# A change to a kernel

A Trainium2 kernel in raw Bass. Each change is traced through the code before it is run; then its result is given, and at the end why.

## The inputs

From the reference program:

~~~python
D_MODEL = 1024
BATCH = 1
SEQ = 512
DEPTH = 2
D_MIX = D_MODEL
A_WIDTH = D_MIX // 2
B_WIDTH = D_MIX - A_WIDTH
A_HEADS = 4
A_HEAD_DIM = A_WIDTH // A_HEADS
CHUNK = 128
B_HEADS = 4
B_VAL_DIM = B_WIDTH // B_HEADS
B_KEY_DIM = B_VAL_DIM // 2
QK_WIDTH = B_HEADS * B_KEY_DIM
GATE_RANK = 16
GATE_NORMALIZER = 16.0
N_IN = 2 * A_WIDTH + 2 * QK_WIDTH + 2 * B_WIDTH + 2 * GATE_RANK
D_FF = 2816
CONV_WIDTH = 3
EPS = 1e-6
kernel_name = "hybrid_gmlp_gla_convffn_encoder"
_drawn_inputs = setup_inputs
def setup_inputs(seed: int = 0) -> dict:
    key = jax.random.key(seed)
    ks = jax.random.split(key, 20)
    f32 = jnp.float32
    nrm = lambda k, shape, scale: jax.random.normal(k, shape, f32) * scale
    return {
        "x": nrm(ks[0], (BATCH, SEQ, D_MODEL), 1.0),
        "g_mix": 1.0 + nrm(ks[1], (DEPTH, D_MODEL), 0.02),
        "w_in": nrm(ks[2], (DEPTH, D_MODEL, N_IN), D_MODEL ** -0.5),
        "w_s": nrm(ks[3], (DEPTH, A_HEADS, CHUNK, CHUNK), CHUNK ** -0.5),
        "b_s": 1.0 + nrm(ks[4], (DEPTH, A_HEADS, CHUNK), 0.1),
        "ln_g": 1.0 + nrm(ks[5], (DEPTH, A_HEADS, A_HEAD_DIM), 0.02),
        "ln_b": nrm(ks[6], (DEPTH, A_HEADS, A_HEAD_DIM), 0.02),
        "w_gate_f": nrm(ks[7], (DEPTH, GATE_RANK, QK_WIDTH), GATE_RANK ** -0.5),
        "b_gate_f": nrm(ks[8], (DEPTH, QK_WIDTH), 0.1),
        "w_gate_b": nrm(ks[9], (DEPTH, GATE_RANK, QK_WIDTH), GATE_RANK ** -0.5),
        "b_gate_b": nrm(ks[10], (DEPTH, QK_WIDTH), 0.1),
        "g_gla": 1.0 + nrm(ks[11], (DEPTH, B_HEADS, B_VAL_DIM), 0.02),
        "w_out": nrm(ks[12], (DEPTH, D_MIX, D_MODEL), D_MIX ** -0.5),
        "g_ffn": 1.0 + nrm(ks[13], (DEPTH, D_MODEL), 0.02),
        "w_up": nrm(ks[14], (DEPTH, D_MODEL, 2 * D_FF), D_MODEL ** -0.5),
        "conv_w": nrm(ks[15], (DEPTH, CONV_WIDTH, 2 * D_FF), CONV_WIDTH ** -0.5),
        "conv_b": nrm(ks[16], (DEPTH, 2 * D_FF), 0.02),
        "w_down": nrm(ks[17], (DEPTH, D_FF, D_MODEL), D_FF ** -0.5),
        "g_final": 1.0 + nrm(ks[18], (D_MODEL,), 0.02),
    }
def setup_inputs(seed=0):
    import zlib
    import numpy as np
    out = dict(_drawn_inputs(seed))
    spreads = {}
    factors = {'ln_g': 4.7,
     'ln_b': 4.745,
     'b_gate_f': 3.6,
     'b_gate_b': 3.343,
     'g_gla': 5.315,
     'g_ffn': 2.988,
     'conv_b': 3.093,
     'g_final': 2.906}
    for name, (base, spread) in spreads.items():
        noise = np.random.default_rng([zlib.crc32(name.encode()), seed]).standard_normal(out[name].shape)
        drawn = base * np.exp(spread * noise) if base else spread * noise
        out[name] = __import__('jax').numpy.asarray(drawn.astype(out[name].dtype))
    for name, factor in factors.items():
        out[name] = (out[name] * factor).astype(out[name].dtype)
    return out
~~~

## The kernel

This version passes the check below. Parts that the changes do not touch are left out, as marked.

~~~python
from contextlib import ExitStack
import concourse.bass as bass
from concourse import mybir
F32 = mybir.dt.float32
F32R = mybir.dt.float32r
U32 = mybir.dt.uint32
ALU = mybir.AluOpType
AXIS = mybir.AxisListType
ACT = mybir.ActivationFunctionType
P = 128
D, S, DEPTH = 1024, 512, 2
KT = D // P
# ... lines 13 to 18 left out
LAST_TILES = FT - FULL_PARTS * KT
EPS = 1e-6
RING = 4
SLAB = KT * P
N_K, N_Q, N_VB, N_VA, N_U, N_G, N_OUT = 0, 2, 4, 8, 12, 16, 20
N_FFN = N_OUT + KT
PART = 3 * KT
N_LAST = N_FFN + FULL_PARTS * PART
NS = N_LAST + 2 * LAST_TILES + KT
assert NS % RING == 0 and N_FFN % RING == 0 and N_LAST % RING == 0 and LAST_TILES % 2 == 0
HALVES = (slice(0, S // 2), slice(S // 2, S))
H = S // 2
KP = KT // 2
# ... lines 32 to 43 left out
X_GROUPS = ((0,), (1,), (2,), (3,), (4, 5), (6, 7))
W_PARTS = (slice(0, 2 * P), slice(2 * P, 4 * P), slice(4 * P, SLAB))
def encoder(nc, xT, slabs, rank_w, gate_w, gate_b, spatial_w, spatial_b, ln_gb, gains, gla_gain, conv, consts, outT):
    with ExitStack() as ctx:
        def sb(name, shape, dt=F32):
            return ctx.enter_context(nc.sbuf_tensor(name, shape, dt))
        def sem(name):
            return ctx.enter_context(nc.semaphore(name))
# ... lines 52 to 71 left out
        sum_s2 = sb("sum_s2", [P, SLAB])
# ... lines 73 to 76 left out
        RW = KT * 2 * RANK
# ... lines 78 to 101 left out
        ident, after = (consts_sb[:, i * P:(i + 1) * P] for i in range(2))
# ... lines 103 to 119 left out
        sum_s4, sum_s1 = mixer_sb[:, 0:SLAB], mixer_sb[:, SLAB:2 * SLAB]
        second_raw = {1: slot(4, 2), 3: slot(6, 2)}
        t_raw, even_copy = slot(20, 2), slot(22)[:, 0:H]
        acc = [ctx.enter_context(nc.psum_tensor(f"acc{i}", [P, S], F32)) for i in range(RING)]
# ... lines 124 to 126 left out
        gated = [y[1], y[3]]
# ... lines 128 to 141 left out
        def rank_of(L):
            raw = rank_raw[:, bass.ds(L * RW, RW)].rearrange("p (k r) -> p k r", k=KT)
# ... lines 144 to 147 left out
        raw_part = [[sem(f"raw_part{j}_{part}") for part in range(2)] for j in range(2)]
# ... lines 149 to 152 left out
        raw_loaded = [sem(f"raw_loaded{i}") for i in range(RING)]
        second_loaded = {j: sem(f"second_loaded{j}") for j in (1, 3)}
        hi_done, lo_done = sem("hi_done"), sem("lo_done")
        group_used = sem("group_used")
        acc_ready = sem("acc_ready")
# ... lines 158 to 189 left out
        feat_hi_done, feat_ready = sem("feat_hi_done"), sem("feat_ready")
        x_done = sem("x_done")
        y_ready, centre_done, taps_done = sem("y_ready"), sem("centre_done"), sem("taps_done")
        silu_done, gated_done = sem("silu_done"), sem("gated_done")
# ... lines 194 to 196 left out
        hi_sum, lo_sum = sem("hi_sum"), sem("lo_sum")
        sum_done, sum_done_pool = sem("sum_done"), sem("sum_done_pool")
        unit_done, unit_added = sem("unit_done"), sem("unit_added")
        even_copied, t2_done, t_done = sem("even_copied"), sem("t2_done"), sem("t_done")
        t_hi_done, t_ready = sem("t_hi_done"), sem("t_ready")
        waits_passed = sem("waits_passed")
        NF = KT + FT
        NX = 4 * KT
        NY = 2 * FT
        def on_its_own(eng):
            eng.sem_inc(waits_passed, 1)
        def raw(j):
            return w_raw[:, j * SLAB:(j + 1) * SLAB]
        def raw_of(g, j):
            return second_raw[j] if g and j in second_raw else raw(j)
        def quads_at(L, part):
            return L * FULL_PARTS + part, part * PART + (N_FFN + 2 * KT)
        def load_x(eng, g):
            first, n = X_GROUPS[g][0], len(X_GROUPS[g])
# ... lines 216 to 220 left out
        def _(sp):
            def load_slab(L, q, j):
                sp.wait_ge(lo_done, L * NS + q * RING + (j + 1))
                sp.dma_start(w_raw[:, j * SLAB:(j + 1) * SLAB],
                             slabs[bass.ds(L * NS + q * RING + j, 1), :, :].rearrange("o p n -> (o p) n")
                             ).then_inc(raw_loaded[j], 16)
            def load_part(j, part):
                w = W_PARTS[part]
                sp.dma_start(w_raw[:, j * SLAB + w.start:j * SLAB + w.stop],
                             slabs[j:j + 1, :, w].rearrange("o p n -> (o p) n")
                             ).then_inc(raw_part[j][part] if part < 2 else raw_loaded[j], 16)
# ... lines 232 to 239 left out
            load_x(sp, 5)
            sp.dma_start(rank_raw[:, 0:DEPTH * RW], rank_w).then_inc(rank_loaded, 16)
            load_slab(0, 0, 2)
            load_slab(0, 0, 3)
            with sp.Fori(0, DEPTH) as L:
                with sp.If(L > 0):
                    for j in range(RING):
                        load_slab(L, 0, j)
                with sp.If(L < 1):
                    sp.dma_start(consts_sb[:, :], consts).then_inc(vec_loaded, 16)
                    sp.dma_start(gla_sb[:, :], gla_gain).then_inc(vec_loaded, 16)
                    sp.dma_start(conv_sb[:, :], conv).then_inc(vec_loaded, 16)
                    sp.dma_start(gate_b_sb[:, :], gate_b).then_inc(vec_loaded, 16)
                for dst, src in (
                        (gate_sb[:, :], gate_w[bass.ds(L, 1), :, :].rearrange("o p n -> (o p) n")),
                        (spatial_sb[:, :], spatial_w[bass.ds(L, 1), :, :].rearrange("o p n -> (o p) n")),
                        (spatial_b_sb[:, :], spatial_b[bass.ds(L, 1), :].broadcast_to([P, HEADS * P])),
                        (ln_sb[:, :], ln_gb[bass.ds(L, 1), :].broadcast_to([P, 2 * HEADS * P]))):
                    sp.dma_start(dst, src).then_inc(par_loaded, 16)
                def load_groups(first, end):
                    with sp.Fori(first, end) as q:
                        for j in range(RING):
                            load_slab(L, q, j)
                def load_second_quad(part):
                    m, slab = quads_at(L, part)
                    n = L * NS + slab + RING
                    def load(j, done):
                        sp.dma_start(raw_of(1, j), slabs[bass.ds(n + j, 1), :, :].rearrange("o p n -> (o p) n")
# ... lines 268 to 281 stand in the diff
                    load_groups(before, second)
                    load_second_quad(part)
                    before = second + 1
                load_groups(before, NS // RING)
            def store(half, first, n):
                w = HALVES[half]
                sp.wait_ge(final_done, half * KT + first + n)
                sp.dma_start(outT[first * P:(first + n) * P, w].rearrange("(k p) s -> p k s", p=P),
                             slot(12 + first, n).rearrange("p (k s) -> p k s", k=n)[:, :, w]
                             ).then_inc(out_stored, 16)
            stores = [(0, m, 2) for m in range(0, KT, 2)] + [(1, 0, 2), (1, 2, 2), (1, 4, 2), (1, 6, 1), (1, 7, 1)]
            for half, first, n in stores:
                store(half, first, n)
            sp.wait_ge(out_stored, 16 * len(stores))
        @block.gpsimd
        def _(pool):
            pool.memset(ones, 1.0).then_inc(ones_set, 1)
            pool.memset(eps[:, :], EPS).then_inc(lo_done, RING)
            for j, part in ((0, 0), (1, 0), (0, 1), (1, 1), (0, 2), (1, 2)):
# ... lines 301 to 303 left out
                else:
                    pool.wait_ge(hi_done, j + 1)
                pool.tensor_tensor(w_lo[:, w], w_raw[:, w], w_hi[:, w].bitcast(F32),
                                   ALU.subtract).then_inc(lo_part[j] if part < 2 else lo_done, 1)
            pool.wait_ge(xg_ready, KT)
            for j in (2, 3):
                w = slice(j * SLAB, (j + 1) * SLAB)
                pool.wait_ge(hi_done, j + 1)
                pool.tensor_tensor(w_lo[:, w], w_raw[:, w], w_hi[:, w].bitcast(F32),
                                   ALU.subtract).then_inc(lo_done, 1)
            def low_slabs(L, first, end):
                with pool.Fori(L * (NS // RING) + first // RING, L * (NS // RING) + end // RING) as q:
                    for j in range(RING):
                        pool.wait_ge(hi_done, q * RING + (j + 1))
                        low(j, raw(j)).then_inc(lo_done, 1)
            def low(slot_of, source):
                w = slice(slot_of * SLAB, (slot_of + 1) * SLAB)
                return pool.tensor_tensor(w_lo[:, w], source, w_hi[:, w].bitcast(F32), ALU.subtract)
            def low_quads(L, part):
                m, slab = quads_at(L, part)
                n = L * NS + slab
                pool.wait_ge(hi_sum, 6 * m + 1)
                low(0, raw(0)).then_inc(lo_sum, 1)
# ... lines 327 to 363 stand in the diff
                    low_slabs(L, before, N_FFN + part * PART + 2 * KT)
                    low_quads(L, part)
                    before = N_FFN + (part + 1) * PART
                low_slabs(L, before, NS)
        @block.scalar
        def _(act):
            def split_hi(j):
                w = slice(j * SLAB, (j + 1) * SLAB)
                act.activation(w_hi[:, w], w_raw[:, w], ACT.Copy).then_inc(hi_done, 1)
            def split_after(L, n):
                act.wait_ge(raw_loaded[n % RING], 16 * (L * (NS // RING)) + 16 * (n // RING + 2))
                split_hi(n % RING)
            def gain_hi(m, r):
                act.activation(xg_hi[:, bass.ds(m * S, S)], x[:, bass.ds(m * S, S)], ACT.Copy,
# ... lines 378 to 380 left out
            def emit(m, j, r, x_count, final_norm_after):
                act.wait_ge(*x_count)
                on_its_own(act)
# ... lines 384 to 386 left out
                on_its_own(act)
# ... lines 388 to 391 left out
            def root(name, done, count, r_ap, scale, n):
                act.wait_ge(side_ready, count)
                act.activation(r_ap, side(name)[:, 0:n], ACT.Sqrt, bias=eps[:, 0:1], scale=scale).then_inc(done, 1)
# ... lines 395 to 399 left out
            def rank_hi(L):
                act.activation(rank_part(0), rank_of(L), ACT.Copy).then_inc(rank_hi_done, 1)
# ... lines 402 to 406 left out
            def split_part(j, part):
# ... lines 408 to 410 left out
                else:
                    act.wait_ge(raw_loaded[j], 16)
                act.activation(w_hi[:, w], w_raw[:, w],
                               ACT.Copy).then_inc(hi_part[j] if part < 2 else hi_done, 1)
# ... lines 415 to 434 left out
            act.wait_ge(raw_loaded[2], 16)
# ... lines 436 to 438 left out
            act.wait_ge(raw_loaded[3], 16)
            split_hi(3)
            with act.Fori(0, DEPTH) as L:
                def acc_at(n):
                    act.wait_ge(acc_ready, L * NS + n)
# ... lines 444 to 469 left out
                for t in range(4):
# ... lines 471 to 478 left out
                    act.activation(total[:, t * CH:(t + 1) * CH],
                                   cum[:, :].rearrange("p (c i) -> p c i", c=CH)[:, :, edge],
                                   ACT.Copy, scale=1.0 / 16).then_inc(total_done, 1)
# ... lines 482 to 491 left out
                for t in range(CH):
# ... lines 493 to 495 left out
                    act.activation(vb[t], acc[t][:, :], ACT.Copy, scale=rstd[:, t:t + 1]).then_inc(vb_done, 1)
# ... lines 497 to 508 left out
                def copy_score(h):
                    act.wait_ge(scored[h % 2], L * 4 + (2 * (h // 2) + 1))
                    act.activation(A[h], side(f"score_f{h}")[:, :], ACT.Copy).then_inc(score_copied, 1)
# ... lines 512 to 544 left out
                def hi_of(count, src, k):
                    act.wait_ge(*count)
                    act.activation(featT(True, k), src, ACT.Copy).then_inc(feat_hi_done, 1)
# ... lines 548 to 570 left out
                with act.Fori(0, KT // RING) as q:
                    for j in range(RING):
                        m = q * RING + j
                        act.wait_ge(acc_ready, L * NS + q * RING + (N_OUT + j + 1))
                        act.wait_ge(raw_loaded[j], 16 * (L * (NS // RING)) + 16 * q + 16 * (N_OUT // RING + 2))
# ... lines 576 to 578 left out
                def up_quad(slab, tile, feat):
                    for b in range(2):
                        f = L * FT + tile + b
                        for v in range(2):
# ... lines 583 to 589 left out
                            act.wait_ge(raw_loaded[j], 16 * (L * (NS // RING)) + 4 * slab + 32)
# ... lines 591 to 594 left out
                        act.wait_ge(gated_done, f + 1)
                        on_its_own(act)
                        act.activation(feat(b), gated[b], ACT.Copy).then_inc(feat_hi_done, 1)
                def raw_at(j, slab):
                    act.wait_ge(raw_loaded[j], 16 * (L * (NS // RING)) + 4 * slab + 16)
                def unit_hi(slot_of, source, done):
                    act.activation(w_hi[:, slot_of * SLAB:(slot_of + 1) * SLAB], source, ACT.Copy).then_inc(done, 1)
                def up_pair(slab, tile, stage, even, odd, t_of, down=None):
                    f = L * FT + tile
                    def centre(b, v):
# ... lines 605 to 607 left out
                        on_its_own(act)
# ... lines 609 to 617 left out
                    if down is not None:
                        m, first = down
                    centre(0, 0)
                    if down is None:
                        next_hi(0)
                    else:
                        raw_at(0, first)
                        unit_hi(0, raw(0), hi_sum)
                    silu(0)
                    centre(0, 1)
# ... lines 628 to 647 stand in the diff
                        next_hi(3)
                    else:
                        act.wait_ge(acc_ready, L * NS + slab + RING)
# ... lines 651 to 689 stand in the diff
                    act.wait_ge(unit_done, 14 * m + 13)
                    raw_at(1, slab + 2 * RING)
                    split_hi(1)
                    act.wait_ge(unit_done, 14 * m + 14)
                    raw_at(2, slab + 2 * RING)
                    split_hi(2)
                    raw_at(3, slab + 2 * RING)
                    split_hi(3)
                def last_down(slab, m, next_first):
                    j = m % RING
                    act.wait_ge(acc_ready, L * NS + slab + (m + 1))
                    with act.If(L * NS + (slab + m + RING) < DEPTH * NS):
                        act.wait_ge(raw_loaded[j], 16 * (L * (NS // RING)) + 4 * slab + 16 * (m // RING) + 32)
                        split_hi(j)
                    emit(m, j, L * 2 + 2, (x_done, L * NX + (m + NX - KT + 1 + RING)), not next_first)
                with act.Fori(0, FULL_PARTS) as part:
                    def stage_of(k, down=None):
                        hi, at = (feat_hi, feat2_hi)[k // 2], (k % 2) * 2 * S
                        up_pair(part * PART + (N_FFN + k * RING), part * KT + 2 * k,
                                L * (FULL_PARTS * KP) + part * KP + k,
                                lambda a: hi[:, at + a:at + a + H], hi[:, at + S:at + 2 * S],
                                t_hi[:, k * 3 * H:(k + 1) * 3 * H], down)
# ... lines 712 to 714 left out
                    stage_of(3, quads_at(L, part))
# ... lines 716 to 744 left out
        def _(dve):
            def gain_lo(m, r):
                w = bass.ds(m * S, S)
                dve.wait_ge(xg_hi_done, r * KT + m + 1)
                dve.scalar_tensor_tensor(out=xg_lo[:, w], in0=x[:, w], scalar=gains_sb[:, bass.ds(r * KT + m, 1)],
                                         in1=xg_hi[:, w].bitcast(F32), op0=ALU.mult,
                                         op1=ALU.subtract).then_inc(xg_ready, 1)
            def add_square(m, r, buffer):
# ... lines 753 to 755 left out
                else:
                    dve.wait_ge(ssq_added, r * KT + m)
                    dve.tensor_tensor(ssq_part if m < KT - 1 else ssq[:, :], ssq_part, sq[buffer],
                                      ALU.add).then_inc(ssq_added, 1)
# ... lines 760 to 765 left out
            def rank_lo(L):
                dve.wait_ge(rank_hi_done, L + 1)
                dve.tensor_tensor(rank_part(1), rank_of(L), rank_part(0).bitcast(F32),
                                  ALU.subtract).then_inc(rank_lo_done, 1)
            dve.sem_inc(x_done, RING)
# ... lines 771 to 785 left out
            with dve.Fori(0, DEPTH) as L:
                def acc_at(n):
                    dve.wait_ge(acc_ready, L * NS + n)
# ... lines 789 to 798 left out
                for t in range(2):
                    acc_at(N_K + t + 1)
                    dve.tensor_tensor(kT[t], acc[t][:, :], rstdT[:, :], ALU.mult).then_inc(kT_done, 1)
# ... lines 802 to 810 left out
                for t in range(4):
                    dve.wait_ge(softplus_done, L * 12 + (8 + t + 1))
                    dve.wait_ge(negative_done, L * 4 + (t + 1))
                    for c in range(CH):
                        first, last = c * P, (c + 1) * P - 1
                        w = slice(first, last + 1) if t < 2 else slice(last, first - 1 if c else None, -1)
                        dve.tensor_tensor_scan(side(f"z{t}")[:, w], side(f"z{t}")[:, w], softplus[t][:, w], 0.0,
                                               ALU.add, ALU.subtract).then_inc(cum_done, 1)
# ... lines 819 to 853 left out
                def scale_u(h):
                    acc_at(N_U + h + 1)
                    dve.tensor_tensor(u[:, h * S:(h + 1) * S], acc[h][:, :], rstdT[:, :], ALU.mult).then_inc(u_lin, 1)
# ... lines 857 to 864 left out
                def layernorm(t):
                    for h in range(HEADS):
                        i = t * HEADS + h
                        vi = va[:, i * P:(i + 1) * P]
                        dve.tensor_scalar(vi, vi, mv[:, i * 2:i * 2 + 1], ln_rstd[:, i:i + 1],
                                          ALU.subtract, ALU.mult).then_inc(vhat_done, 1)
# ... lines 871 to 874 left out
                    dve.tensor_tensor(vt, vt, ln_sb[:, S:2 * S], ALU.add).then_inc(vn_done, 1)
                def sum_o(h):
                    dve.wait_ge(osq_done, L * 4 + (h + 1))
                    dve.tensor_reduce(o_sum[:, h * CH:(h + 1) * CH], osq[h].rearrange("p (c e) -> p c e", c=CH),
                                      AXIS.X, ALU.add).then_inc(o_sum_done, 1)
# ... lines 880 to 909 left out
                def scale_g(h):
                    acc_at(N_G + h + 1)
                    dve.tensor_tensor(g[h], acc[h][:, :], rstdT[:, :], ALU.mult).then_inc(g_lin, 1)
                def mix(h):
                    side_wait(f"mix{h}")
                    dve.tensor_tensor(mt[h].rearrange("p (c i) -> p c i", c=CH),
                                      side(f"mix{h}")[:, :].rearrange("p (c i) -> p c i", c=CH),
                                      spatial_b_sb[:, h * P:(h + 1) * P].unsqueeze(1).broadcast_to([P, CH, P]),
                                      ALU.add).then_inc(mixed, 1)
# ... lines 919 to 921 left out
                def lo_of(src, k):
                    dve.wait_ge(feat_hi_done, L * NF + (k + 1))
                    dve.tensor_tensor(featT(False, k), src, featT(True, k).bitcast(F32),
                                      ALU.subtract).then_inc(feat_ready, 1)
# ... lines 926 to 951 left out
                def add_to_x(n, m, j):
                    dve.wait_ge(acc_ready, n + 1)
                    dve.tensor_tensor(x[:, bass.ds(m * S, S)], x[:, bass.ds(m * S, S)], acc[j][:, :],
                                      ALU.add).then_inc(x_done, 1)
# ... lines 956 to 962 left out
                def up_quad(slab, tile, feat, feat_lo_of):
                    def low_part(b):
                        dve.wait_ge(feat_hi_done, L * NF + tile + (b + KT + 1))
                        dve.tensor_tensor(feat_lo_of(b), gated[b], feat(b).bitcast(F32),
                                          ALU.subtract).then_inc(feat_ready, 1)
                    for b in range(2):
                        f = L * FT + tile + b
                        for v in range(2):
                            j = 2 * b + v
                            coef = (f * 2 + v) * 4
                            dve.wait_ge(acc_ready, L * NS + slab + (j + 1))
                            dve.tensor_tensor(y[j], acc[j][:, :], rstdT[:, :],
# ... lines 975 to 979 left out
                            for tap, to, of in ((0, z[j][:, 1:S], y[j][:, 0:S - 1]),
                                                (2, z[j][:, 0:S - 1], y[j][:, 1:S])):
                                dve.scalar_tensor_tensor(out=to, in0=of,
                                                         scalar=conv_sb[:, bass.ds(coef + tap, 1)], in1=to,
                                                         op0=ALU.mult, op1=ALU.add).then_inc(taps_done, 1)
                                dve.wait_ge(taps_done, f * 4 + (2 * v + tap // 2 + 1))
                        dve.wait_ge(silu_done, f + 1)
                        dve.tensor_tensor(gated[b], silu_of[b], z[2 * b + 1], ALU.mult).then_inc(gated_done, 1)
                    low_part(1)
                def pair_parts(k):
                    hi, lo = (feat_hi, feat2_hi)[k // 2], (feat_lo, feat2_lo)[k // 2]
                    at = (k % 2) * 2 * S
                    return (lambda a, n: hi[:, at + a:at + a + n]), (lambda a, n: lo[:, at + a:at + a + n])
                def odd_low(part, k):
                    hi, lo = pair_parts(k)
                    t_at = slice(k * 3 * H, (k + 1) * 3 * H)
                    stage = L * (FULL_PARTS * KP) + part * KP + k
                    dve.wait_ge(feat_hi_done, L * NF + part * KT + (KT + 2 * k + 2))
                    dve.tensor_tensor(lo(S, S), gated[1], hi(S, S).bitcast(F32), ALU.subtract).then_inc(feat_ready, 1)
# ... lines 999 to 1011 stand in the diff
                    def taps(b, v):
                        j = 2 * b + v
                        coef = ((f + b) * 2 + v) * 4
                        dve.wait_ge(centre_done, (f + b) * 2 + v + 1)
                        dve.wait_ge(y_ready, (f + b) * 2 + v + 1)
                        for tap, to, of in ((0, z[j][:, 1:S], y[j][:, 0:S - 1]),
                                            (2, z[j][:, 0:S - 1], y[j][:, 1:S])):
                            dve.scalar_tensor_tensor(out=to, in0=of,
                                                     scalar=conv_sb[:, bass.ds(coef + tap, 1)], in1=to,
                                                     op0=ALU.mult, op1=ALU.add).then_inc(taps_done, 1)
                            dve.wait_ge(taps_done, (f + b) * 4 + (2 * v + tap // 2 + 1))
                    def gate(b):
                        dve.wait_ge(silu_done, f + b + 1)
                        dve.tensor_tensor(gated[b], silu_of[b], z[2 * b + 1], ALU.mult).then_inc(gated_done, 1)
                    scale(0)
                    if k:
                        odd_low(part, k - 1)
                    taps(0, 0)
# ... lines 1030 to 1039 stand in the diff
                                      ALU.subtract).then_inc(feat_ready, 1)
                    dve.wait_ge(even_copied, stage + 1)
                    dve.tensor_tensor(t1, gated[0][:, H:S], even_copy, ALU.subtract).then_inc(t_done, 1)
                    taps(1, 0)
                    dve.wait_ge(t_hi_done, stage * 2 + 1)
# ... lines 1045 to 1051 stand in the diff
                    dve.tensor_tensor(t2, gated[1][:, H:S], t1, ALU.subtract).then_inc(t2_done, 1)
# ... lines 1053 to 1092 stand in the diff
                    add_unit(0, 1, 0, 2, units + 7, x_done)
                    add_unit(1, 0, 0, 3, units + 8, unit_added)
                    add_unit(1, 1, 1, 1, units + 9, unit_added)
                    add_unit(1, 0, 1, 3, units + 10, unit_added)
                    add_unit(1, 0, 0, 2, units + 11, x_done, added + 4)
                    add_unit(1, 1, 1, 3, units + 12, x_done, added + 5)
                    add_unit(1, 0, 1, 1, units + 13, x_done, added + 6)
                    add_unit(1, 1, 0, 3, units + 14, x_done)
                with dve.Fori(0, FULL_PARTS) as part:
                    for k in range(KP):
# ... lines 1103 to 1107 left out
                def last_down(m):
                    add_to_x(L * NS + (m + N_LAST + 2 * LAST_TILES), m, m % RING)
# ... lines 1110 to 1121 left out
            def add_half(half, m):
# ... lines 1123 to 1125 left out
                dve.tensor_tensor(x_half, x_half, half_bank(half, m)[:, w], ALU.add).then_inc(x_half_done, 1)
            def add_square_half(half, m):
# ... lines 1128 to 1133 left out
                dve.tensor_tensor(total_sq[:, w], ssq_part[:, w], sq[m % 2][:, w], ALU.add).then_inc(ssq_half_done, 1)
# ... lines 1135 to 1165 left out
        def _(pe):
# ... lines 1167 to 1178 left out
            def project(j, source, blocks=KT, ready=None):
# ... lines 1180 to 1183 left out
                last.then_inc(acc_ready, 1)
            def project_pair(source, blocks, ready):
                early = blocks - 2
                for k, j in ([(k, j) for j in range(2) for k in range(early)]
# ... lines 1188 to 1191 left out
                    if k == blocks - 1:
                        last.then_inc(acc_ready, 1)
# ... lines 1194 to 1207 left out
            for L in range(DEPTH):
                def slab_wait(n):
                    pe.wait_ge(lo_done, L * NS + (n + 1 + RING))
                for tiles in ((0, 1), (2, 3), (4, 5), (6,), (7,)):
                    part = min(tiles[0] // 2, 2)
                    for k in tiles:
                        for j in range(2):
                            if k == 0:
                                pe.wait_ge(x_done, L * NX + (j + 1))
                            if k == 0:
                                pe.wait_ge(hi_part[j], 1)
                                if L > 0:
                                    pe.wait_ge(hi_done, L * NS + (j + 1))
                            if k == 2:
                                pe.wait_ge(hi_part[j], 2)
                            if k == 4:
                                pe.wait_ge(hi_done, L * NS + (j + 1))
# ... lines 1225 to 1229 left out
                    for j in range(2):
# ... lines 1231 to 1240 left out
                        if tiles[-1] == KT - 1:
                            last.then_inc(acc_ready, 1)
# ... lines 1243 to 1389 left out
                with pe.Fori(0, KT // RING) as q:
                    for j in (1, 2, 3):
                        pe.wait_ge(lo_done, L * NS + q * RING + (N_OUT + j + 1 + RING))
                        pe.wait_ge(g_lin, L * 4 + (j + 1))
                        pe.wait_ge(x_done, L * NX + q * (j + 1) + RING)
# ... lines 1395 to 1398 left out
                def up_first(slab, x_before, with_scale):
                    for j in range(RING):
                        slab_wait(slab + j)
                        pe.wait_ge(x_done, L * NX + (x_before + RING + (j + 1 if with_scale or j != 1 else 3) + RING))
# ... lines 1403 to 1407 left out
                def up_rest(slab, y_before, quads):
                    with pe.Fori(1, quads) as q:
                        for j in range(RING):
                            pe.wait_ge(lo_done, L * NS + q * RING + (slab + j + 1 + RING))
                            pe.wait_ge(y_ready, L * NY + q * RING + (y_before + j + 1 - RING))
                            project(j, xg)
                def down_tile(j, q, slab, x_before, y_before, blocks, feats):
                    pe.wait_ge(lo_done, L * NS + q * RING + (slab + j + 1 + RING))
                    pe.wait_ge(y_ready, L * NY + (y_before + j + 1))
                    pe.wait_ge(x_done, L * NX + q * (j + 1) + (x_before + RING))
# ... lines 1418 to 1421 left out
                def unit(bank, slot_of, pairs, moving, first):
                    for k in pairs:
                        for r in range(2):
                            a = slot_of * SLAB + r * (SLAB // 2) + k * P
                            xh, xl = moving(k)
                            out = acc[bank][:, r * H:(r + 1) * H]
                            pe.matmul(out, w_hi[:, a:a + P], xh, start=(first and k == 0 and r == 0), stop=False,
                                      skip_group_check=True)
                            pe.matmul(out, w_hi[:, a:a + P], xl, start=False, stop=False, skip_group_check=True)
                            last = pe.matmul(out, w_lo[:, a:a + P], xh, start=False, stop=(k == KP - 1),
                                             skip_group_check=True)
                    return last
                def part_of(odd, half):
                    def moving(k):
                        w = slice(half * H, (half + 1) * H)
                        return tuple(featT(hi, 2 * k + odd)[:, w] for hi in (True, False))
                    return moving
                def t_part(i):
                    def moving(k):
                        a = k * 3 * H + (i - 2) * H
                        return t_hi[:, a:a + H], t_lo[:, a:a + H]
                    return moving
                b11, t1, b21, b22 = part_of(0, 0), part_of(0, 1), part_of(1, 0), part_of(1, 1)
                t2, t3, t4 = t_part(2), t_part(3), t_part(4)
                every_pair = range(KP)
                def down_quads(part):
                    m, slab = quads_at(L, part)
                    n = L * NS + slab + RING
                    feats = L * NF + KT + part * KT
                    stages = 2 * KP * m
                    ys = L * NY + part * 2 * KT + 2 * KT - RING
                    xs = L * NX + RING + KT + part * KT
                    pe.wait_ge(lo_sum, 6 * m + 1)
                    pe.wait_ge(y_ready, ys + 1)
                    pe.wait_ge(feat_ready, feats + KT - 1)
                    unit(0, 0, every_pair, b11, True).then_inc(unit_done, 1)
                    pe.wait_ge(lo_sum, 6 * m + 2)
                    pe.wait_ge(y_ready, ys + 2)
                    pe.wait_ge(t_ready, stages + 2 * KP - 1)
# ... lines 1461 to 1503 stand in the diff
                    slab = N_FFN + part * PART
                    up_first(slab, part * KT, part == 0)
                    up_rest(slab, part * 2 * KT, tiles // 2)
                    places = (slab + 2 * tiles, (part + 1) * KT, part * 2 * KT + 2 * tiles - RING, tiles,
                              (part + 1) * KT)
                    if part < FULL_PARTS:
                        down_quads(part)
                    else:
                        for j in (1, 2, 3):
# ... lines 1513 to 1517 left out
            def half_tile(half, m, blocks):
                j, w = m % RING, HALVES[half]
                n = (DEPTH - 1) * NS + N_LAST + 2 * LAST_TILES + m
                if half == 0:
                    pe.wait_ge(lo_done, n + 1 + RING)
                pe.wait_ge(x_done, (DEPTH - 1) * NX + 3 * KT + m + 2 * half - RING + 1 + RING)
# ... lines 1524 to 1573 left out
    R = G + B_W
# ... lines 1575 to 1583 left out
        for first in range(0, FT, KT):
# ... lines 1585 to 1623 left out
~~~

## The check

Each version is built for the chip and then run in the instruction-level simulator with its race detector on. The run must end, and the outputs must be finite and agree with the reference within bounds. A version can fail by a data race, a semaphore race, a deadlock, NaN or inf, wrong values, a read of memory that it has not written, or a refusal by the build. The simulator fills memory that was never written with NaN and refuses most reads of bytes that still belong to an earlier tile.

## Change 1, to the kernel above

~~~diff
--- before.py
+++ after.py
@@ -268,14 +268,13 @@
                                      ).then_inc(done, 16)
                     for j in second_raw:
                         load(j, second_loaded[j])
-                    for j in range(RING):
+                    sp.wait_ge(sum_done_pool, 4 * m + 4)
+                    load(0, raw_loaded[0])
+                    sp.wait_ge(lo_sum, 6 * m + 3)
+                    load(2, raw_loaded[2])
+                    for j in second_raw:
                         sp.wait_ge(lo_done, n + j + 1)
-                        if j == 0:
-                            sp.wait_ge(sum_done, 6 * m + 2)
-                        if j in second_raw:
-                            sp.sem_inc(raw_loaded[j], 16)
-                        else:
-                            load(j, raw_loaded[j])
+                        sp.sem_inc(raw_loaded[j], 16)
                 before = 1
                 for part in range(FULL_PARTS):
                     second = (quads_at(0, part)[1] + RING) // RING
@@ -327,37 +326,40 @@
                 pool.wait_ge(raw_loaded[1], 16 * (n // RING) + 16)
                 pool.wait_ge(raw_loaded[3], 16 * (n // RING) + 16)
                 if m:
-                    pool.wait_ge(sum_done, 6 * m)
+                    pool.wait_ge(sum_done, 4 * m)
                 pool.tensor_tensor(sum_s1, raw(1), raw(3), ALU.add).then_inc(sum_done_pool, 1)
-                pool.wait_ge(sum_done_pool, 2 * m + 1)
+                pool.wait_ge(sum_done_pool, 4 * m + 1)
                 pool.tensor_tensor(sum_s2[:, :], sum_s1, raw(0), ALU.subtract).then_inc(sum_done_pool, 1)
                 pool.wait_ge(hi_sum, 6 * m + 2)
                 low(1, sum_s1).then_inc(lo_sum, 1)
+                pool.wait_ge(raw_loaded[2], 16 * (n // RING) + 16)
+                pool.wait_ge(sum_done_pool, 4 * m + 2)
+                pool.tensor_tensor(sum_s4, raw(2), sum_s2[:, :], ALU.subtract).then_inc(sum_done_pool, 1)
                 pool.wait_ge(hi_done, n + 1)
                 low(2, sum_s2[:, :]).then_inc(lo_done, 1)
                 pool.wait_ge(hi_sum, 6 * m + 3)
                 low(3, raw(2)).then_inc(lo_sum, 1)
+                pool.tensor_tensor(raw(1), raw(0), raw(1), ALU.subtract).then_inc(sum_done_pool, 1)
                 pool.wait_ge(hi_done, n + 2)
+                low(1, sum_s4).then_inc(lo_done, 1)
+                pool.wait_ge(hi_done, n + 3)
                 low(0, raw(1)).then_inc(lo_done, 1)
-                pool.wait_ge(hi_done, n + 3)
-                low(1, sum_s4).then_inc(lo_done, 1)
                 pool.wait_ge(hi_done, n + 4)
-                low(2, raw(3)).then_inc(lo_done, 1)
+                low(3, raw(3)).then_inc(lo_done, 1)
                 pool.wait_ge(hi_sum, 6 * m + 4)
-                low(3, raw(0)).then_inc(lo_sum, 1)
+                low(2, raw(0)).then_inc(lo_sum, 1)
                 pool.wait_ge(hi_sum, 6 * m + 5)
                 low(1, sum_s1).then_inc(lo_sum, 1)
                 pool.wait_ge(hi_sum, 6 * m + 6)
                 low(0, raw(2)).then_inc(lo_sum, 1)
                 pool.wait_ge(hi_done, n + 5)
-                pool.wait_ge(sum_done, 6 * m + 6)
-                low(2, sum_s2[:, :]).then_inc(lo_done, 1)
+                low(3, sum_s2[:, :]).then_inc(lo_done, 1)
                 pool.wait_ge(hi_done, n + 6)
-                low(3, second_raw[1]).then_inc(lo_done, 1)
+                low(2, second_raw[1]).then_inc(lo_done, 1)
                 pool.wait_ge(hi_done, n + 7)
                 low(1, sum_s4).then_inc(lo_done, 1)
                 pool.wait_ge(hi_done, n + 8)
-                low(2, second_raw[3]).then_inc(lo_done, 1)
+                low(3, second_raw[3]).then_inc(lo_done, 1)
             for L in range(DEPTH):
                 before = RING if L == 0 else 0
                 for part in range(FULL_PARTS):
@@ -628,20 +630,21 @@
                     if down is None:
                         next_hi(1)
                     else:
-                        act.wait_ge(sum_done_pool, 2 * m + 1)
+                        act.wait_ge(sum_done_pool, 4 * m + 1)
                         unit_hi(1, sum_s1, hi_sum)
                     act.wait_ge(gated_done, f + 1)
                     act.activation(even_copy, gated[0][:, 0:H], ACT.Copy).then_inc(even_copied, 1)
                     act.activation(even(0), gated[0][:, 0:H], ACT.Copy).then_inc(feat_hi_done, 1)
+                    if down is not None:
+                        act.wait_ge(acc_ready, L * NS + slab + RING - 1)
+                        act.wait_ge(sum_done_pool, 4 * m + 2)
+                        unit_hi(2, sum_s2[:, :], hi_done)
                     centre(1, 0)
                     act.wait_ge(t_done, stage * 2 + 1)
                     on_its_own(act)
                     act.activation(even(H), t_raw[:, 0:H], ACT.Copy).then_inc(t_hi_done, 1)
                     if down is None:
                         next_hi(2)
-                    else:
-                        act.wait_ge(sum_done_pool, 2 * m + 2)
-                        unit_hi(2, sum_s2[:, :], hi_done)
                     silu(1)
                     if down is None:
                         centre(1, 1)
@@ -651,39 +654,42 @@
                         raw_at(2, first)
                         unit_hi(3, raw(2), hi_sum)
                         centre(1, 1)
-                        act.wait_ge(unit_done, 14 * m + 1)
-                        act.wait_ge(sum_done, 6 * m + 2)
-                        unit_hi(0, raw(1), hi_done)
+                    act.wait_ge(gated_done, f + 2)
+                    on_its_own(act)
+                    act.activation(odd, gated[1], ACT.Copy).then_inc(feat_hi_done, 1)
+                    if down is not None:
+                        act.wait_ge(unit_done, 14 * m + 2)
+                        act.wait_ge(sum_done_pool, 4 * m + 3)
+                        unit_hi(1, sum_s4, hi_done)
                     act.wait_ge(t_done, stage * 2 + 2)
                     on_its_own(act)
-                    act.activation(odd, gated[1], ACT.Copy).then_inc(feat_hi_done, 1)
                     act.activation(t_of, t_raw[:, H:4 * H], ACT.Copy).then_inc(t_hi_done, 1)
                 def down_quads(part):
                     m, slab = quads_at(L, part)
-                    act.wait_ge(unit_done, 14 * m + 2)
-                    unit_hi(1, sum_s4, hi_done)
+                    act.wait_ge(sum_done_pool, 4 * m + 4)
+                    unit_hi(0, raw(1), hi_done)
                     act.wait_ge(unit_done, 14 * m + 3)
-                    unit_hi(2, raw(3), hi_done)
+                    unit_hi(3, raw(3), hi_done)
                     act.wait_ge(unit_done, 14 * m + 4)
                     raw_at(0, slab + RING)
-                    unit_hi(3, raw(0), hi_sum)
+                    unit_hi(2, raw(0), hi_sum)
                     act.wait_ge(unit_done, 14 * m + 5)
-                    act.wait_ge(sum_done, 6 * m + 3)
+                    act.wait_ge(sum_done, 4 * m + 1)
                     unit_hi(1, sum_s1, hi_sum)
                     act.wait_ge(unit_done, 14 * m + 6)
                     raw_at(2, slab + RING)
                     unit_hi(0, raw(2), hi_sum)
                     act.wait_ge(unit_done, 14 * m + 7)
-                    act.wait_ge(sum_done, 6 * m + 5)
-                    unit_hi(2, sum_s2[:, :], hi_done)
+                    act.wait_ge(sum_done, 4 * m + 3)
+                    unit_hi(3, sum_s2[:, :], hi_done)
                     act.wait_ge(unit_done, 14 * m + 8)
-                    unit_hi(3, second_raw[1], hi_done)
+                    unit_hi(2, second_raw[1], hi_done)
                     act.wait_ge(unit_done, 14 * m + 9)
-                    act.wait_ge(sum_done, 6 * m + 6)
+                    act.wait_ge(sum_done, 4 * m + 4)
                     unit_hi(1, sum_s4, hi_done)
                     act.wait_ge(unit_done, 14 * m + 10)
                     act.wait_ge(second_loaded[3], 16 * m + 16)
-                    unit_hi(2, second_raw[3], hi_done)
+                    unit_hi(3, second_raw[3], hi_done)
                     act.wait_ge(unit_done, 14 * m + 11)
                     raw_at(0, slab + 2 * RING)
                     split_hi(0)
@@ -999,13 +1005,24 @@
                     dve.wait_ge(t_hi_done, stage * 2 + 2)
                     dve.tensor_tensor(t_lo[:, t_at], t_raw[:, H:4 * H], t_hi[:, t_at].bitcast(F32),
                                       ALU.subtract).then_inc(t_ready, 1)
+                def add_unit(g, i, half, bank, n_units, done, before=None):
+                    if before is not None:
+                        dve.wait_ge(unit_added, before)
+                    dve.wait_ge(unit_done, n_units)
+                    to = x[:, g * RING * S:(g + 1) * RING * S].rearrange("p (r i t s) -> p r i t s", r=2, i=2, t=2)
+                    of = acc[bank][:, :].rearrange("p (r s) -> p r s", r=2)
+                    if half is None:
+                        to, of = to[:, :, i, :, :], of.unsqueeze(2).broadcast_to([P, 2, 2, H])
+                    else:
+                        to = to[:, :, i, half, :]
+                    dve.tensor_tensor(to, to, of, ALU.add).then_inc(done, 1)
                 def up_pair(part, k):
                     f = L * FT + part * KT + 2 * k
                     slab = part * PART + (N_FFN + k * RING)
                     stage = L * (FULL_PARTS * KP) + part * KP + k
                     hi, lo = pair_parts(k)
                     t1, t2, t3, t4 = (t_raw[:, i * H:(i + 1) * H] for i in range(4))
-                    m, first = quads_at(L, part)
+                    m, _ = quads_at(L, part)
                     def scale(j):
                         dve.wait_ge(acc_ready, L * NS + slab + (j + 1))
                         dve.tensor_tensor(y[j], acc[j][:, :], rstdT[:, :], ALU.mult).then_inc(y_ready, 1)
@@ -1030,10 +1047,6 @@
                     scale(1)
                     taps(0, 1)
                     gate(0)
-                    if k == KP - 1:
-                        dve.wait_ge(sum_done_pool, 2 * m + 2)
-                        dve.wait_ge(raw_loaded[2], 16 * (L * (NS // RING)) + 4 * first + 16)
-                        dve.tensor_tensor(sum_s4, raw(2), sum_s2[:, :], ALU.subtract).then_inc(sum_done, 1)
                     scale(2)
                     dve.wait_ge(feat_hi_done, L * NF + part * KT + (KT + 2 * k + 1))
                     dve.tensor_tensor(lo(0, H), gated[0][:, 0:H], hi(0, H).bitcast(F32),
@@ -1045,7 +1058,7 @@
                     dve.tensor_tensor(lo(H, H), t1, hi(H, H).bitcast(F32), ALU.subtract).then_inc(t_ready, 1)
                     scale(3)
                     if k == KP - 1:
-                        dve.tensor_tensor(raw(1), raw(0), raw(1), ALU.subtract).then_inc(sum_done, 1)
+                        add_unit(0, 0, 0, 0, 14 * m + 1, unit_added)
                     taps(1, 1)
                     gate(1)
                     dve.wait_ge(gated_done, f + 2)
@@ -1053,40 +1066,28 @@
                     dve.wait_ge(t2_done, stage + 1)
                     dve.tensor_tensor(t4, gated[1][:, 0:H], t2, ALU.subtract)
                     dve.tensor_tensor(t3, t2, gated[0][:, 0:H], ALU.subtract).then_inc(t_done, 1)
-                def add_unit(g, i, half, bank, n_units, done, before=None):
-                    if before is not None:
-                        dve.wait_ge(unit_added, before)
-                    dve.wait_ge(unit_done, n_units)
-                    to = x[:, g * RING * S:(g + 1) * RING * S].rearrange("p (r i t s) -> p r i t s", r=2, i=2, t=2)
-                    of = acc[bank][:, :].rearrange("p (r s) -> p r s", r=2)
-                    if half is None:
-                        to, of = to[:, :, i, :, :], of.unsqueeze(2).broadcast_to([P, 2, 2, H])
-                    else:
-                        to = to[:, :, i, half, :]
-                    dve.tensor_tensor(to, to, of, ALU.add).then_inc(done, 1)
                 def down_quads(part):
                     m, slab = quads_at(L, part)
                     n = L * NS + slab
                     units, added = 14 * m, 6 * m
                     loads = 16 * (L * (NS // RING)) + 4 * slab + 32
-                    add_unit(0, 0, 0, 0, units + 1, unit_added)
+                    add_unit(0, 1, 1, 1, units + 2, unit_added)
                     odd_low(part, KP - 1)
-                    add_unit(0, 1, 1, 1, units + 2, unit_added)
                     dve.wait_ge(second_loaded[1], 16 * m + 16)
                     dve.wait_ge(second_loaded[3], 16 * m + 16)
                     dve.wait_ge(lo_sum, 6 * m + 2)
                     dve.tensor_tensor(sum_s1, second_raw[1], second_raw[3], ALU.add).then_inc(sum_done, 1)
-                    add_unit(0, 0, 1, 0, units + 3, unit_added)
+                    add_unit(0, 0, 0, 2, units + 3, x_done, added + 1)
+                    add_unit(0, 0, 1, 0, units + 4, unit_added)
                     dve.wait_ge(raw_loaded[0], loads)
                     dve.tensor_tensor(second_raw[1], raw(0), second_raw[1], ALU.subtract).then_inc(sum_done, 1)
-                    add_unit(0, 0, 0, 2, units + 4, x_done, added + 1)
-                    dve.wait_ge(sum_done, 6 * m + 3)
+                    dve.wait_ge(sum_done, 4 * m + 1)
                     dve.wait_ge(lo_done, n + 1 + RING)
                     dve.tensor_tensor(sum_s2[:, :], sum_s1, raw(0), ALU.subtract).then_inc(sum_done, 1)
                     add_unit(0, 0, 1, 1, units + 5, x_done, added + 3)
                     dve.wait_ge(raw_loaded[2], loads)
-                    dve.wait_ge(sum_done, 6 * m + 5)
-                    dve.wait_ge(lo_done, n + 3 + RING)
+                    dve.wait_ge(sum_done, 4 * m + 3)
+                    dve.wait_ge(lo_done, n + 2 + RING)
                     dve.tensor_tensor(sum_s4, raw(2), sum_s2[:, :], ALU.subtract).then_inc(sum_done, 1)
                     add_unit(0, 1, None, 0, units + 6, x_done, added + 2)
                     dve.wait_ge(x_done, L * NX + part * KT + (KT + RING + 3))
@@ -1461,43 +1462,45 @@
                     unit(1, 1, every_pair, t1, True).then_inc(unit_done, 1)
                     pe.wait_ge(lo_sum, 6 * m + 3)
                     pe.wait_ge(y_ready, ys + 3)
-                    unit(2, 3, range(0, 2), b21, True)
+                    unit(2, 3, range(0, 3), b21, True)
                     pe.wait_ge(lo_done, n + 1)
                     pe.wait_ge(unit_added, 6 * m + 1)
                     unit(0, 2, range(0, 3), t2, False)
+                    pe.wait_ge(feat_ready, feats + KT)
+                    unit(2, 3, range(3, 4), b21, False).then_inc(unit_done, 1)
+                    pe.wait_ge(lo_done, n + 2)
+                    pe.wait_ge(unit_added, 6 * m + 2)
+                    unit(1, 1, range(0, 2), b22, False)
                     pe.wait_ge(t_ready, stages + 2 * KP)
                     unit(0, 2, range(3, 4), t2, False).then_inc(unit_done, 1)
-                    pe.wait_ge(feat_ready, feats + KT)
-                    unit(2, 3, range(2, 4), b21, False).then_inc(unit_done, 1)
+                    unit(1, 1, range(2, 4), b22, False).then_inc(unit_done, 1)
                     pe.wait_ge(lo_done, n + 3)
-                    pe.wait_ge(unit_added, 6 * m + 2)
-                    unit(1, 1, every_pair, b22, False).then_inc(unit_done, 1)
                     pe.wait_ge(unit_added, 6 * m + 3)
                     unit(0, 0, every_pair, t3, False).then_inc(unit_done, 1)
                     pe.wait_ge(lo_done, n + 4)
                     pe.wait_ge(x_done, xs + 1)
-                    unit(2, 2, every_pair, t4, True).then_inc(unit_done, 1)
+                    unit(2, 3, every_pair, t4, True).then_inc(unit_done, 1)
                     pe.sem_inc(acc_ready, RING)
                     pe.wait_ge(lo_sum, 6 * m + 4)
                     pe.wait_ge(y_ready, ys + 4)
-                    unit(3, 3, every_pair, b11, True).then_inc(unit_done, 1)
+                    unit(3, 2, every_pair, b11, True).then_inc(unit_done, 1)
                     pe.wait_ge(lo_sum, 6 * m + 5)
                     pe.wait_ge(x_done, xs + 2)
                     unit(1, 1, every_pair, t1, True).then_inc(unit_done, 1)
                     pe.wait_ge(lo_done, n + 5)
                     pe.wait_ge(unit_added, 6 * m + 4)
-                    unit(3, 2, every_pair, t2, False).then_inc(unit_done, 1)
+                    unit(3, 3, every_pair, t2, False).then_inc(unit_done, 1)
                     pe.wait_ge(lo_sum, 6 * m + 6)
                     pe.wait_ge(x_done, xs + 4)
                     unit(2, 0, every_pair, b21, True).then_inc(unit_done, 1)
                     pe.wait_ge(lo_done, n + 6)
                     pe.wait_ge(unit_added, 6 * m + 6)
-                    unit(3, 3, every_pair, t3, False).then_inc(unit_done, 1)
+                    unit(3, 2, every_pair, t3, False).then_inc(unit_done, 1)
                     pe.wait_ge(lo_done, n + 7)
                     unit(1, 1, every_pair, b22, False).then_inc(unit_done, 1)
                     pe.wait_ge(lo_done, n + 8)
                     pe.wait_ge(x_done, xs + 6)
-                    unit(3, 2, every_pair, t4, False).then_inc(unit_done, 1)
+                    unit(3, 3, every_pair, t4, False).then_inc(unit_done, 1)
                     pe.sem_inc(acc_ready, RING)
                 for part in range(FULL_PARTS + 1):
                     tiles = KT if part < FULL_PARTS else LAST_TILES
~~~

### Trace

1. Hunks, in order.
- SP `load_second_quad`: raw(0) reload gated by `sum_done_pool` 4m+4, raw(2) by `lo_sum` 6m+3; `sem_inc` remains for slots 1 and 3.
- Pool `low_quads`: takes over sum_s4 and the in-place raw(1); w_lo slots 2 and 3 change roles.
- Act `up_pair` and `down_quads`: the hi of sum_s2 is earlier, `odd` is earlier, sum_s4 goes before raw(1); slots 2 and 3 exchanged.
- DVE: `add_unit` moves up, its first call goes into stage k=3; two sums removed; `sum_done` becomes 4 per m.
- PE `down_quads`: units split and reordered, slots renamed, banks kept.

2. Counters. Pool's `sum_done_pool` increments per m are sum_s1, sum_s2, sum_s4, raw(1): four. DVE's `sum_done` increments are sum_s1, second_raw[1], sum_s2, sum_s4: four. At m=0 Act waits for 1, 3 and 4; at m=1 for 5, 7 and 8, and Pool's `sum_done, 4 * m` is 4. A middle m=2 gives base 8 on both. All printed users were rescaled.

3. hi_done order on Act: slot 2 sum_s2 (n+1), slot 1 sum_s4 (n+2), slot 0 raw(1) (n+3), slot 3 raw(3) (n+4). Then hi_sum 4, 5, 6 are slot 2 raw(0), slot 1 sum_s1, slot 0 raw(2). Then slot 3 sum_s2 (n+5), slot 2 second_raw[1] (n+6), slot 1 sum_s4 (n+7), slot 3 second_raw[3] (n+8). Pool's `low` calls use the same slot and source at every count. Sources match.

4. PE products. PE's n is Pool's n plus RING, which matches the RING preset of `lo_done`. Slot 2 gets t2 at n+1, slot 1 gets b22 at n+2, slot 0 gets t3 at n+3, slot 3 gets t4 at n+4. In the second quad slot 2 gets b11, slot 3 t2, slot 0 b21, slot 2 t3, slot 1 b22, slot 3 t4. Each weight keeps its former moving operand and bank. Values are preserved.

5. unit_done by hand: 1 bank 0 b11; 2 bank 1 t1; 3 bank 2 b21 (the `range(3, 4)` piece); 4 bank 0 t2; 5 bank 1 b22; 6 bank 0 t3; 7 bank 2 t4; 8 to 14 follow as before. Units 3 and 4 changed places; does DVE follow? `add_unit(0, 0, 0, 2, units + 3, ...)` reads bank 2 and `add_unit(0, 0, 1, 0, units + 4, ...)` reads bank 0. Yes.

6. PSUM reuse. `unit_added` 1 is bank 0 in stage 3, 2 is bank 1, 3 is bank 0 after unit 4. PE waits for 1 before t2 into bank 0, 2 before b22 into bank 1, 3 before t3 into bank 0. Bank 2's t4 waits for `xs + 1`, which is the bank 2 add. Bank 1's second t1 waits for `xs + 2`, the bank 1 add of unit 5. No reader overlaps a writer.
Start bits: only k=0, r=0 with `first` starts. Bank 2's pieces are `range(0, 3)` True and `range(3, 4)` False, so the tail accumulates. The Trainium skill's PSUM page says that a start clears the bits of the whole bank; r=1 therefore overwrites, and banks 0 and 1 being interleaved with bank 2 does not disturb it. The split of b22 into 0..1 and 2..3 uses False throughout and adds to t1's product, as intended.

7. w_hi and w_lo reuse. Does `unit_hi(0, raw(1), hi_done)` lack the removed `unit_done, 14 * m + 1`? Act has already waited for 14m+2 inside the same part's `up_pair`, so b11 is finished. Slot 1 sum_s4 waits for 2; slot 3 raw(3) waits for 3, its b21; slot 2 raw(0) waits for 4, its t2; slot 1 sum_s1 for 5; slot 0 raw(2) for 6; slot 3 sum_s2 for 7; slot 2 second_raw[1] for 8; slot 1 for 9; slot 3 for 10. At the end slot 2's last unit is 12 and slot 3's is 14; `split_hi(2)` and `split_hi(3)` follow the wait for 14. The early `unit_hi(2, sum_s2)` waits for acc_ready slab+3, the third tile of stage 3, the last reader of slot 2. Pool's low writes follow through hi counts.

8. Raw and sum buffers. Pool's raw(1) subtraction overwrites what sum_s1 read; `sum_done_pool, 4 * m + 1` was waited for earlier. SP reloads raw(0) after 4m+4: its readers are Act's hi_sum 1, which Pool waited for, and Pool's low, sum_s2 and that subtraction. A Q7 core does its own share in order, and the elementwise operands stay on one core's partitions, so later completion covers earlier ones. raw(2) after lo_sum 3: sum_s4 and low(3) both precede on Pool, and hi_sum 3 covers Act.
DVE's later sum_s2 waits for n+1, after Pool's sum_s4 read it. DVE's sum_s4 waits `lo_done, n + 2 + RING`, now exactly low(1, sum_s4). Pool's dropped `sum_done, 6 * m + 6`: low(3, sum_s2) is covered by hi_done n+5, for which Act waited on sum_done 3; low(1, sum_s4) likewise on 4. The next raw(0) and raw(2) loads wait for Pool n+5 and n+7, past DVE's sums 3 and 4. Pool's next sum_s4 write follows `sum_done, 4 * m`. The layout of mixer_sb besides these views is left out; Pool reaches the write only after hi_sum 6m+1, in stage 3.

9. Could the added waits form a cycle? DVE in stage 3 needs unit 1 before `taps(1, 1)`. Unit 1 needs lo_sum 1, scale(0) and even low feats+7, all earlier on Pool, DVE and Act. Act needs unit 2 before t_of; unit 2 needs t_ready stages+7, which is lo(H, H), issued before `scale(3)`, plus lo_sum 2. No gate(1) result is involved. Unit 3 needs feats+KT from `odd_low(part, KP - 1)`, which follows the unit 2 add and needs `odd` and t_of; Act reaches both after unit 2. Before unit 3 PE issues b21 and t2 for pairs 0..2, with feats+6 and stages+6 already ready. b22 at n+2 needs Pool's sum_s4 low, free of unit 3. DVE's sum_s1 needs only second loads and lo_sum 2. Last trip: unit 14 needs xs+6 as formerly. The chain advances.

10. `odd` before t_done: gated[1] is ready at `gated_done, f + 2`, the count of `gate(1)`. feat_hi_done stays even then odd, so odd_low's 2k+2 holds. PE's readers of the previous part's features precede this part's acc_ready on PE. Closed.

11. x ordering. Stage 3's add writes x at i=0, half 0; the bank 2 add waits for added+1. `(0, 0, 1, 1)` waits for added+3, the bank 0 add, and `(0, 1, None, 0)` for added+2. `add_unit` is defined before `up_pair`; `first` has no printed DVE use left. Names resolve.

12. Weighing: no fault was met. The riskiest new access is Pool's in-place raw(1) with raw(0) reloaded behind it, closed by `sp.wait_ge(sum_done_pool, 4 * m + 4)`; next is slot 0's hi, closed by Act's earlier wait for 14m+2. The remaining doubt is in left-out lines. The forecast is that the check will pass.

Verdict before the run: it passes the check (chance of passing: 87 in 100).

### Result

The version failed with a data race.

~~~text
PsumBankConflict: PSUM bank conflict (core 0): Activation READ(side3) and the earlier DVE READ(side3) both use PSUM bank 7, partitions 0-31, and nothing orders them: the earlier instruction is DVE instruction #211 and engine Activation is only synchronized with DVE instructions through #210.
Prior Instruction I-3360 : DVE TensorTensor wait:S[gated_done]>=R[DVE_tmp_3355] out=[dt.float32@arena_set+10496:[[11776, 128], [1, 256]]] in=[dt.float32@side3_set+256:[[512, 128], [1, 256]], dt.float32@arena_set+10240:[[11776, 128], [1, 256]]] op=AluOpType.subtract  update:S[t2_done]++1
Current Instruction I-1397 : ACT Activation out=[dt.float32r@feat_hi_set+512:[[2048, 128], [1, 512]]] in=[dt.float32@side3_set:[[512, 128], [1, 512]], 0, 1, 0] func=ActivationFunctionType.Copy  update:S[feat_hi_done]++1
~~~

## Trying a fix

Activation I-1397 reads 512 columns of `side3` into `feat_hi`: the copy of `gated[1]` in `up_pair`. DVE #211, I-3360, reads `side3` from column 256: `dve.tensor_tensor(t2, gated[1][:, H:S], t1, ALU.subtract)`. DVE issues it after the same `gated_done, f + 2` that released the copy. Act therefore knows DVE only through #210, the `gate(1)` product, and two engines may read bank 7 together. The `t4` subtraction behind it reads `gated[1]` as well. The change moved `odd` above `act.wait_ge(t_done, stage * 2 + 2)`, which the later `t3` increments. Step 10 checked only that the value was ready. The repair must order all these reads. Restoring that one placement covers `t2` and `t4`, adds no DVE wait, and leaves the earlier `sum_s4` split in place.

~~~diff
--- before.py
+++ after.py
@@ -655,7 +655,4 @@
                         unit_hi(3, raw(2), hi_sum)
                         centre(1, 1)
-                    act.wait_ge(gated_done, f + 2)
-                    on_its_own(act)
-                    act.activation(odd, gated[1], ACT.Copy).then_inc(feat_hi_done, 1)
                     if down is not None:
                         act.wait_ge(unit_done, 14 * m + 2)
@@ -664,4 +661,5 @@
                     act.wait_ge(t_done, stage * 2 + 2)
                     on_its_own(act)
+                    act.activation(odd, gated[1], ACT.Copy).then_inc(feat_hi_done, 1)
                     act.activation(t_of, t_raw[:, H:4 * H], ACT.Copy).then_inc(t_hi_done, 1)
                 def down_quads(part):
~~~

`t_done` at `stage * 2 + 2` follows `gate(1)`, `t2` and `t4` on DVE, so `odd` meets no open read of bank 7. The order of `feat_hi_done` increments stays even, then odd. In the last stage `odd` now also waits behind unit 2, but units 1 and 2 need only the even feature and earlier sums, so no cycle forms. The main risk is a second fault in the reordered quads that this stop hid; the step-by-step recount found none. Chance of passing: 85 in 100.

The patched version passed the check.

The run confirms that every read of `gated[1]` is now ordered; the patched version was not run on a chip. The patch cures the fault and gives up only `odd` being early. A DVE wait before t2 for the `feat_hi_done` count that `odd` raises would order the same reads the other way round; that version was not run. "Step 10 checked only" is too narrow: it also checked `feat_hi_done` order and PE's readers. "Need only the even feature and earlier sums" leaves out waits: both units also wait for `y_ready`, and unit 2 for `t_ready, stages + 2 * KP - 1`. None of these waits needs the last stage's `odd`, so no cycle forms through them.

## Why change 1 failed

Rule, from the message and the Trainium skill's PSUM page: two engines may not access one bank and quadrant unordered, two reads included. Before the change, Act's wait for `t_done` placed `odd` behind DVE's in-order t2, t4 and t3. On a chip the fault does harm if the reads overlap in time: the page measures ScalarE and VectorE reads colliding as status 1004 and mostly wrong data.

The trace in hindsight. Step 10 went wrong at "Closed." Its clause "gated[1] is ready at `gated_done, f + 2`" is true, and so is its order of `feat_hi_done`. For `gated[1]`, though, it asked whether the value was written and not which memory holds it or which DVE instructions read it after that count. Step 6's "No reader overlaps a writer" applied the same narrow rule, and only to the acc banks.

The assignment of the `y` tiles is left out, but the printed code gives signs of PSUM: `even_copy = slot(22)[:, 0:H]` lets t1 pair a `gated` operand with an SBUF copy, as the limit of one PSUM tensor input requires. The former `odd` also waited for `t_done`, after the t2 and t4 reads. The two `gated_done, f + 2` waits, on Act and DVE, are both printed.

Step 9's "Act reaches both after unit 2" is false for `odd` in the failing version, which issues it before `act.wait_ge(unit_done, 14 * m + 2)`. In the patched version it is true of both copies, and the run ended without a deadlock. Step 12 named Pool's in-place raw(1) as the riskiest new access and did not weigh the move of `odd`. No second fault showed.

To carry over. When an Act or DVE read of a PSUM tile is moved to an earlier wait, list every access by another engine to that bank and quadrant that the new wait leaves unordered with it, reads included, since two reads collide as well.
